# A change to a kernel

A Trainium2 kernel in raw Bass. Each change is traced through the code before it is run; then its result is given, and at the end why.

## The inputs

From the reference program:

~~~python
D_MODEL = 1024
BATCH = 1
SEQ = 256
DEPTH = 2
GRID_W = 64
CTX_LEN = 256
M_HEADS = 4
M_HEAD_DIM = 128
M_WIDTH = M_HEADS * M_HEAD_DIM
M_CHUNK = 128
M_CONV = 5
MLA_HEADS = 8
MLA_Q_RANK = 256
MLA_KV_RANK = 128
MLA_NOPE = 64
MLA_ROPE = 32
MLA_V = 64
MLA_QK = MLA_NOPE + MLA_ROPE
G_HEADS = 8
G_KV_HEADS = 2
G_HEAD_DIM = 64
N_BRANCH = 3
BRANCH_W = 512
D_FF = 2816
Q_BLOCK = 128
ROPE_THETA = 10000.0
EPS = 1e-6
IN_SPLITS = (M_WIDTH, M_WIDTH, M_WIDTH, M_WIDTH, 4 * M_HEADS,
             MLA_Q_RANK, MLA_KV_RANK, MLA_ROPE,
             G_HEADS * G_HEAD_DIM, G_KV_HEADS * G_HEAD_DIM, G_KV_HEADS * G_HEAD_DIM,
             N_BRANCH * D_MODEL)
D_IN = sum(IN_SPLITS)
kernel_name = 'hybrid_mlstm_mla_gqa_prefix_block'
_drawn_inputs = setup_inputs
def setup_inputs(seed: int = 0) -> dict:
    key = jax.random.key(seed)
    ks = jax.random.split(key, 24)
    f32 = jnp.float32
    D = D_MODEL
    def nrm(k, shape, scale):
        return jax.random.normal(k, shape, f32) * scale
    def gain(k, shape):
        return 1.0 + 0.02 * jax.random.normal(k, shape, f32)
    gk = jax.random.split(ks[8], 4)
    b_mgate = jnp.stack([
        nrm(gk[0], (DEPTH, M_HEADS), 0.1),
        jax.random.uniform(gk[1], (DEPTH, M_HEADS), f32, 3.0, 6.0),
        nrm(gk[2], (DEPTH, M_HEADS), 0.1),
        jax.random.uniform(gk[3], (DEPTH, M_HEADS), f32, 3.0, 6.0),
    ], axis=1)
    return {
        'x': nrm(ks[0], (BATCH, SEQ, D), 1.0),
        'c': nrm(ks[1], (BATCH, D), 1.0),
        'ctx': nrm(ks[2], (BATCH, CTX_LEN, D), 1.0),
        'c_ctx': nrm(ks[3], (D,), 1.0),
        'w_mod': nrm(ks[4], (DEPTH, D, 9 * D), 0.5 * D ** -0.5),
        'b_mod': nrm(ks[5], (DEPTH, 9 * D), 0.01),
        'g_norm': gain(ks[6], (DEPTH, 3, D)),
        'w_ffn_in': nrm(ks[7], (DEPTH, 2, D, 2 * D_FF), D ** -0.5),
        'w_ffn_out': nrm(ks[9], (DEPTH, 2, D_FF, D), D_FF ** -0.5),
        'w_in': nrm(ks[10], (DEPTH, D, D_IN), D ** -0.5),
        'b_mgate': b_mgate,
        'w_conv': nrm(ks[11], (DEPTH, M_CONV, 1, 2 * M_WIDTH), M_CONV ** -0.5),
        'g_mhead': gain(ks[12], (DEPTH, M_WIDTH)),
        'g_cq': gain(ks[13], (DEPTH, MLA_Q_RANK)),
        'g_ckv': gain(ks[14], (DEPTH, MLA_KV_RANK)),
        'w_uq': nrm(ks[15], (DEPTH, MLA_Q_RANK, MLA_HEADS * MLA_QK), MLA_Q_RANK ** -0.5),
        'w_ukv': nrm(ks[16], (DEPTH, MLA_KV_RANK, MLA_HEADS * (MLA_NOPE + MLA_V)), MLA_KV_RANK ** -0.5),
        'g_q_mla': gain(ks[17], (DEPTH, MLA_QK)),
        'g_k_mla': gain(ks[18], (DEPTH, MLA_QK)),
        'g_q_gqa': gain(ks[19], (DEPTH, G_HEAD_DIM)),
        'g_k_gqa': gain(ks[20], (DEPTH, G_HEAD_DIM)),
        'w_branch': nrm(ks[21], (DEPTH, N_BRANCH, BRANCH_W, D), BRANCH_W ** -0.5),
        'w_out': nrm(ks[22], (DEPTH, D, D), D ** -0.5),
    }
def setup_inputs(seed=0):
    import zlib
    import numpy as np
    out = dict(_drawn_inputs(seed))
    spreads = {}
    factors = {'b_mod': 5.123,
     'g_norm': 8.0,
     'g_mhead': 44.571,
     'g_cq': 8.0,
     'g_ckv': 8.0,
     'g_q_mla': 8.0,
     'g_k_mla': 8.0,
     'g_q_gqa': 8.0,
     'g_k_gqa': 8.0}
    for name, (base, spread) in spreads.items():
        noise = np.random.default_rng([zlib.crc32(name.encode()), seed]).standard_normal(out[name].shape)
        drawn = base * np.exp(spread * noise) if base else spread * noise
        out[name] = __import__('jax').numpy.asarray(drawn.astype(out[name].dtype))
    for name, factor in factors.items():
        out[name] = (out[name] * factor).astype(out[name].dtype)
    return out
~~~

## The kernel

This version passes the check below. Parts that the changes do not touch are left out, as marked.

~~~python
from contextlib import ExitStack
import concourse.bass as bass
import numpy as np
from concourse import mybir
D, T, DEPTH = 1024, 512, 2
CTX = 256
KT = D // 128
DFF = 2816
FT = DFF // 128
MH, MD, MW = 4, 128, 512
TAPS = 5
NT = T // 128
QR, KVR = 256, 128
AH, NOPE, ROPE, AV = 8, 64, 32, 64
AQK = NOPE + ROPE
GH, GKV, GD = 8, 2, 64
NBR, BW = 3, 512
EPS = 1e-6
THETA = 10000.0
GRID_W = 64
RING = 4
LOADS = 8
UNIT = 512
FILL = 0
AB = 4 * (1 - FILL)
NEG = -1e30
STATS = 2 * AH
CQ_, CK_, CV_, CO_ = 0, 512, 1024, 1536
CGATE = 2048
CCQ = CGATE + 4 * MH
CCKV = CCQ + QR
CKR = CCKV + KVR
CGQ = CKR + ROPE
CGK = CGQ + GH * GD
CGV = CGK + GKV * GD
CBG = CGV + GKV * GD
P_NORM, P_CONV = 0, 3 * KT
P_MH = P_CONV + TAPS * 2 * MH
P_CQ = P_MH + MH
P_CKV = P_CQ + QR // 128
P_QG, P_KG, P_QM, P_KM = P_CKV + 1, P_CKV + 2, P_CKV + 3, P_CKV + 4
P_ROWS = P_KM + 1
M_ROWS = 9 * KT
VECTORS = DEPTH * (5 + 6 + 1 + 4)
def tables():
    def rope(dim):
        quarter = dim // 4
        inv = np.float32(THETA) ** (-np.arange(quarter, dtype=np.float32) / np.float32(quarter))
        t = np.arange(T - CTX)
        rows, cols = (t // GRID_W).astype(np.float32), (t % GRID_W).astype(np.float32)
        ang = np.concatenate([rows[:, None] * inv, cols[:, None] * inv], -1).astype(np.float32)
        return np.cos(ang).T, np.sin(ang).T
    def full(dim, head, copies):
# ... lines 54 to 63 left out
        return (np.tile(cos, (copies, 1)), np.tile(sin, (copies, 1)),
# ... lines 65 to 67 left out
    s, t = np.arange(128)[:, None], np.arange(128)[None, :]
    parts["mask"] = np.concatenate([np.where(s <= t, 0.0, NEG), np.where(s >= t, 0.0, NEG)], 1)
    parts["ones"] = np.ones((128, 128))
    parts["sum1"], parts["sum2"] = np.zeros((128, 2 * STATS - 1)), np.zeros((128, 2 * STATS - 2))
    parts["sum1"][:, STATS - 1] = 1
    parts["sum2"][0:64, STATS - 2] = parts["sum2"][64:128, STATS - 1] = 1
    parts["spread"] = np.kron(np.eye(GH + 2 * GKV), np.ones((1, GD)))
    parts["cosg"], parts["sing"], parts["rotg"] = full(GD, GD, 2)
    parts["cosm"], parts["sinm"], parts["rotm"] = full(ROPE, AQK, 1)
    sel = np.zeros((16, 4, 36))
    for h in range(MH):
        sel[h, 0, h] = sel[2 * MH + h, 1, 32 + h] = 1
        sel[MH + h, 2, h] = sel[3 * MH + h, 3, 32 + h] = 1
    parts["sel"] = sel.reshape(16, -1)
    parts["comb"] = np.array([[1, 0], [0, 1], [1, 0], [0, 1]])
    at, width = {}, 0
    for name, a in parts.items():
        at[name] = (width, a.shape[0], a.shape[1])
        width += a.shape[1]
    out = np.zeros((128, width), np.float32)
    for name, a in parts.items():
        w, r, c = at[name]
        out[:r, w:w + c] = a
    return out, at
MODS = 9 * D // UNIT
EDGE, LOOPS = 3, 2
assert 2 * EDGE + LOOPS * LOADS == FT
def beside(l, f):
    if l == 0 and f == 0:
        return 3, MODS - 2 * LOOPS * 3, l
    if f == 1 and l < DEPTH - 1:
        return 4, 0, l + 1
    return 0, 0, l
def mod_first(l):
    return (0, beside(0, 0)[1]) if l == 0 else (2 * LOOPS * beside(l - 1, 1)[0], MODS - 2 * LOOPS * beside(l - 1, 1)[0])
def turn_units(groups):
    out = []
    for m in range(groups):
        out += ["ffn"] + [(m, k) for k in range(KT)] + ["ffn", "turn"]
    return out + ["ffn"] * (LOADS - 2 * groups)
def make_plan():
    plan, size, ends, place = {}, [], [], []
    def add(key, units, n_groups=1, width=UNIT, where=None):
        plan[key] = (len(size), len(ends))
        for _ in range(n_groups):
            size.extend([width] * (units // n_groups))
            ends.append(len(size))
            half = where if where is not None else 1 - place[-1][0] if place else 0
            place.append((half, sum(p[0] == half for p in place)))
    def merge(l, n, where=None):
        for og in range(2):
            add((l, "gate", og, n), KT, where=where)
            add((l, "branch", og, n), BW // 128, where=where)
    for l in range(DEPTH):
        add((l, "mod"), mod_first(l)[1] * KT, mod_first(l)[1])
        add((l, "in", 0), FT // 2 * KT, FT // 2)
        add((l, "out", 0), 2 * (FT + LOOPS * KT * beside(l, 0)[0]), 2)
        for name in ("q", "k", "v"):
            add((l, name), KT)
        add((l, "gates"), 1, 1, KT * 4 * MH)
        assert place[-1][0] == 0
        add((l, "cqkv"), KT, 1, QR + KVR)
        size.append(KT * ROPE)
        ends[-1] += 1
        add((l, "o"), KT)
        add((l, "uq", 0), 2, 1, 4 * AQK)
        add((l, "uq", 1), 2, 1, 4 * AQK)
        add((l, "kn"), 1)
        add((l, "kv"), 1)
        merge(l, 0, FILL)
        add((l, "gq"), KT)
        add((l, "gkv"), KT, 1, 2 * GKV * GD)
        merge(l, 1, FILL)
        merge(l, 2)
        add((l, "wout"), 2 * KT, 2)
        add((l, "in", 1), FT // 2 * KT, FT // 2)
        add((l, "out", 1), 2 * (FT + LOOPS * KT * beside(l, 1)[0]), 2)
    plan["end"] = (len(size), len(ends))
    return plan, size, ends, place
MERGE = [(og, name, k) for og in range(2)
         for name, units in (("gate", KT), ("gates out", 1), ("branch", BW // 128), ("branch out", 1))
         for k in range(units)]
def has_unit(step):
    return 0 <= step < len(MERGE) and "out" not in MERGE[step][1]
def build(nc, t, out, tab_at):
    fp32, f32r = mybir.dt.float32, mybir.dt.float32r
    ALU, ACT, AX = mybir.AluOpType, mybir.ActivationFunctionType, mybir.AxisListType
    plan, size, ends, place = make_plan()
    U = len(size)
    ctx = ExitStack()
    with ctx:
        def sb(name, shape, dt=fp32, where=ctx):
            return where.enter_context(nc.sbuf_tensor(name, shape, dt))
        sems = {}
        def sem(name):
            if name not in sems:
                sems[name] = ctx.enter_context(nc.semaphore(name))
            return sems[name]
        x = sb("x", [128, KT, T])
        h_hi = sb("h_hi", [128, KT, T], f32r)
        h_lo = sb("h_lo", [128, KT, T], f32r)
        w_raw = sb("w_raw", [128, LOADS, UNIT])
        w_hi = sb("w_hi", [128, RING, UNIT], f32r)
        w_lo = sb("w_lo", [128, RING, UNIT], f32r)
        tab = sb("tab", [128, t["tab"].shape[1]])
        cst = sb("cst", [128, 3])
# ... lines 174 to 183 left out
        s_fm = sb("s_fm", [128, 2 * KT])
        s4 = sb("s4", [128, KT, 4], f32r)
        y0h = y0l = None
        big = ExitStack()
        def region(stack, specs):
            return [sb(n, s, d, stack) for n, s, d in specs]
        sq, acc, t1, hn, mid_hi, mid_lo = region(big, [
            ("sq", [128, 2, T], fp32), ("acc", [128, T], fp32), ("t1", [128, 2, T], fp32), ("hn", [128, 2, T], fp32),
            ("mid_hi", [128, FT, T], f32r), ("mid_lo", [128, FT, T], f32r)])
        sil, mt, mrow = sq, t1, hn
        big.close()
        big = ExitStack()
        _, xin, vrow, mvrow = region(big, [("beside_hn", [128, 7, T], fp32), ("xin", [128, NT, D], fp32), ("vrow", [P_ROWS, DEPTH, 128], fp32),
                                        ("mvrow", [M_ROWS, DEPTH, 128], fp32)])
# ... lines 198 to 206 left out
        qk, vaug, R, RN, tok, hsn, dec, mprev, dlog = region(s1, [
            ("qk", [128, 2 * MH, T], fp32), ("vaug", [128, NT, MH, MD + 1], fp32),
            ("R", [36, 6, T], fp32), ("RN", [36, 5, T], fp32), ("tok", [128, 16, 36], fp32),
            ("hsn", [128, MH, NT, MD], fp32), ("dec", [128, 8, 4], fp32), ("mprev", [36, 5], fp32),
            ("dlog", [36, 4], fp32)])
# ... lines 212 to 230 left out
        def attention_scratch(stack, k):
            two = ExitStack()
            nsq, nrm = region(two, [(f"nsq{k}", [128, 2, T], fp32), (f"nrm{k}", [STATS, T], fp32)])
            two.close()
            rotated = [craw[:, i, :].rearrange("p (a n) -> p a n", a=2) for i in range(3)]
            pb, pt, mx, rs = region(stack, [
                (f"pb{k}", [128, 2, T], fp32), (f"pt{k}", [128, 2, NT, 128], fp32),
                (f"mx{k}", [128, 2, 2], fp32), (f"rs{k}", [128, 2, 8], fp32)])
            ob = krs[:, :].rearrange("p (h e) -> p h e", h=8)
            return [nsq, nrm, *rotated, pb, pt, ob, mx, rs]
# ... lines 241 to 254 left out
        ps = ctx.enter_context(nc.psum_tensor("ps", [128, 8, 512], fp32))
        def tb(name, rows=None):
            w, r, c = tab_at[name]
            return tab[0:r, w:w + c]
        ident = tb("ident")
        landed = [sem(f"landed{i}") for i in range(LOADS)]
        hi_done, lo_done = sem("hi_done"), sem("lo_done")
        unit_used = sem("unit_used")
        banks_free = [sem("banks_free0"), sem("banks_free1")]
        def freed(g):
            return banks_free[place[g][0]], place[g][1] + 1
        def bank(g):
            return 4 * place[g][0]
        def last_groups(g):
            return [max(b for b in range(g) if place[b][0] == half) for half in range(2)
                    if any(place[b][0] == half for b in range(g))]
        def norm_group(l, j):
            return plan[(l, "q") if j == 1 else (l, "in", j // 2)][1]
        def norm_banks(l, j):
            b = bank(norm_group(l, j))
            return b, 5 - b
        def first_col(l, only_latent):
            return CTX if l == DEPTH - 1 and only_latent else 0
        def streams(c0):
            return [(s, a, b) for s, a, b in ((1, 0, CTX), (0, CTX, T)) if a >= c0]
        class Chain:
            def __init__(self, eng, name):
                self.eng, self.order, self.counts = eng, sem(name), {}
            def __call__(self, ins, name=None):
                s = sem(name) if name else self.order
                key = name or "order"
                self.counts[key] = self.counts.get(key, 0) + 1
                ins.then_inc(s, 1)
                self.eng.wait_ge(s, self.counts[key])
        def scan_tile(d, j):
            return j if d == 0 else (1, 0, 3, 2)[j]
        def rope_setup(l, a):
            nsq, nrm, nxn, nco, nsi = scr[a][:5]
            cq = first_col(l, True)
            if a == 0:
                tiles = [(k96[:, h, :], 0, P_KM) for h in range(AH)] + [(q96[:, h, :], cq, P_QM) for h in range(AH)]
                return AQK, nxn, nco, nsi, tb("cosm"), tiles
            tiles = [(kg[:, i, :], 0, P_KG) for i in range(GKV)] + [(qg[:, i, :], cq, P_QG) for i in range(4)]
            return 128, nxn, nco, nsi, tb("cosg"), tiles
        def items(l):
            return [(qt, h) for qt in range(first_col(l, True) // 128, NT) for h in range(8)]
        def before(l, a):
            tiles = l * (2 * AH + 4 + GKV) + a * 2 * AH
            return tiles, sum(2 * len(items(p)) for p in range(l)) + a * len(items(l))
        def key_tiles(qt):
            return 2 if qt < 2 else NT
        def y0_bank(l, h):
            return 4 - bank(plan[l, "o"][1]) + h
        block = ctx.enter_context(nc.Block())
        @block.sync
        def _(sp):
# ... lines 311 to 313 left out
            def unit(u, src, shape=None, it=None, per=0):
                if u >= LOADS:
                    need = u - LOADS + 1
                    sp.wait_ge(lo_done, need if it is None else need + it * per)
                n = size[u]
                dst = w_raw[:, u % LOADS, 0:n]
                if shape:
                    dst = dst.rearrange(shape[0], **shape[1])
                sp.dma_start(dst, src).then_inc(landed[u % LOADS], 16)
            def ffn_loads(l, f):
                u0, _ = plan[l, "in", f]
# ... lines 325 to 332 left out
                for g in range(2):
# ... lines 334 to 338 left out
                    with sp.Fori(0, LOOPS) as i:
                        n = [s_ for s_ in turn_units(groups) if s_ != "turn"]
                        ffn_before = 0
                        for j, what in enumerate(n):
                            if what == "ffn":
                                unit(at + j, w[:, bass.ds(i * LOADS + (EDGE + ffn_before), 1), cols],
                                     ("p (a n) -> p a n", {"a": 1}), i, len(n))
                                ffn_before += 1
                            else:
                                m, k = what
                                col = (first + g * LOOPS * groups + m) * UNIT
                                unit(at + j, t["w_mod"][ml, k * 128:(k + 1) * 128,
                                                        bass.ds(i * (groups * UNIT) + col, UNIT)], None, i, len(n))
                    at += LOOPS * len(n)
                    for k in range(EDGE):
                        unit(at + k, w[:, FT - EDGE + k, cols])
            def in_units(l, key, col, width, **kw_):
                u0, _ = plan[(l,) + key]
                for k in range(KT):
                    unit(u0 + k, t["w_in"][l, k * 128:(k + 1) * 128, col:col + width], **kw_)
            def merge_loads(l, n):
                for og in range(2):
                    in_units(l, ("gate", og, n), CBG + n * D + og * 512, 512)
                    for k in range(BW // 128):
                        unit(plan[l, "branch", og, n][0] + k,
                             t["w_branch"][l, n, k * 128:(k + 1) * 128, og * 512:og * 512 + 512])
# ... lines 365 to 458 left out
        def _(act):
            A = nc.scalar.activation
            link = Chain(act, "act_order")
            pos = [0]
            def split(u, it=None, per=0):
                off = (lambda v, m: v if it is None else v + it * m)
                act.wait_ge(landed[u % LOADS], off(16 * (u // LOADS + 1), 16 * per // LOADS))
                if u >= RING:
                    act.wait_ge(unit_used, off(u - RING + 1, per))
                n = size[u]
                A(w_hi[:, u % RING, 0:n], w_raw[:, u % LOADS, 0:n], ACT.Copy).then_inc(hi_done, 1)
            def advance(n):
                for _ in range(n):
                    if pos[0] < U:
                        split(pos[0])
                    pos[0] += 1
            def wait_group(g, it=None, per=0):
                act.wait_ge(unit_used, ends[g] if it is None else ends[g] + it * (per * KT))
            def squares(l, j, tiles):
                m_ = 3 * l + j
                c0 = first_col(l, j == 2)
                g_prev = None if m_ == 0 else plan[(l - 1, "out", 1) if j == 0 else (l, "out", 0) if j == 1 else
                                                   (l, "wout")][1]
                for i in tiles:
                    if g_prev is None:
                        act.wait_ge(sem("x_ready"), NT)
                    elif i % 4 < 3:
                        act.wait_ge(sem("x_new"), 6 * (m_ - 1) + 3 * (i // 4) + i % 4 + 1)
                    else:
                        act.wait_ge(*freed(g_prev + i // 4))
                    if i >= 3:
                        act.wait_ge(sem("sq_added"), (KT - 1) * m_ + i - 2)
                    dst = acc[:, c0:T] if i == 0 else sq[:, i % 2, c0:T]
                    A(dst, x[:, i, c0:T], ACT.Square).then_inc(sem("sq"), 1)
# ... lines 493 to 507 left out
            def ffn(l, f):
                done = FT // 2 * (2 * l + f)
                c0 = first_col(l, f == 1)
                n = T - c0
                u0, g0 = plan[l, "in", f]
                def evac(b, g, it=None):
                    wait_group(g0 + b, it, 2)
                    s4_ = bank(g0 + b)
                    A(sil[:, :, 0:n], ps[:, s4_:s4_ + 2, 0:n], ACT.Silu).then_inc(sem("sil"), 1)
                    fs, fv = freed(g0 + b)
                    act.wait_ge(fs, fv if it is None else fv + it)
                    A(mid_hi[:, bass.ds(2 * g, 2) if it is not None else slice(2 * g, 2 * g + 2), 0:n],
                      mt[:, :, 0:n], ACT.Copy).then_inc(sem("mid_hi"), 1)
                advance(KT)
                evac(0, 0)
                with act.Fori(0, FT // 4) as i:
                    for b in (1, 2):
                        for j in range(KT):
                            split(pos[0] + (b - 1) * KT + j, i, 2 * KT)
                        evac(b, i * 2 + b, i)
                pos[0] += 2 * KT * (FT // 4)
                _, g0 = plan[l, "out", f]
                groups = beside(l, f)[0]
                for g in range(2):
                    last = (l, f, g) == (DEPTH - 1, 1, 1)
                    per = LOADS + groups * KT
                    advance(EDGE)
                    with act.Fori(0, LOOPS - last) as i:
                        j = 0
                        for what in turn_units(groups):
                            if what == "turn":
                                continue
                            split(pos[0] + j, i, per)
                            j += 1
                            if what != "ffn" and what[1] == KT - 1:
                                act.wait_ge(unit_used, pos[0] - RING + j + i * per)
                                A(mrow[0:4, 0, :], ps[0:4, 4 - bank(g0 + g), :], ACT.Copy).then_inc(sem("mod_rows"), 1)
                    pos[0] += (LOOPS - last) * per
                    if f == 0 and g == 1:
                        squares(l, 1, range(4))
                    advance(EDGE + last * per)
            def qk_norm(l, a, fill):
                P, xn, co, si, cos, tiles = rope_setup(l, a)
                nsq, nrm = scr[a][:2]
                tb_, ib_ = before(l, a)
                per, rows = (AQK, STATS) if a == 0 else (GD, 2 * len(tiles))
                if a == 0:
                    act.wait_ge(sem(f"kr_spread_{l}"), 1)
                for i, (dst, c0, _) in enumerate(tiles):
                    if i >= 2:
                        act.wait_ge(sem("qss"), tb_ + i - 1)
                    A(nsq[0:P, i % 2, c0:T], dst[:, c0:T], ACT.Square).then_inc(sem("qsq"), 1)
                    if i % 4 == 3:
                        next(fill, None)
                act.wait_ge(sem("qss"), tb_ + len(tiles))
                A(nrm[0:rows, :], ps[0:rows, AB, :], ACT.Sqrt, bias=cst[0:rows, 0:1],
                  scale=1.0 / per).then_inc(sem("qrms"), 1)
                next(fill, None)
                next(fill, None)
                for i in range(len(tiles)):
                    next(fill, None)
            def attention(l, a, fill):
                pb, pt, ob, mx, rs = scr[a][5:]
                tb_, ib_ = before(l, a)
                scale = (AQK if a == 0 else GD) ** -0.5
                its = items(l)
                def weights(i):
                    qt, h = its[i]
                    n = key_tiles(qt) * 128
                    act.wait_ge(sem("amax"), ib_ + i + 1)
                    A(pb[:, i % 2, 0:n], ps[:, AB + i % 2, 0:n], ACT.Exp, bias=mx[:, i % 2, 1:2], scale=scale,
                      accum_out=rs[:, qt % 2, h:h + 1]).then_inc(sem("aexp"), 1)
                def output(qt, n):
                    act.wait_ge(sem("aot"), ib_ // 8 + n + 1)
                    A(y_hi[1 + a][:, :, qt * 128:(qt + 1) * 128],
                      ps[:, AB + 2, :].rearrange("p (k n) -> p k n", n=128), ACT.Copy).then_inc(sem("ayh"), 1)
# ... lines 584 to 592 left out
            def merge_steps(l, n):
                n_q = T - first_col(l, True)
                for s_, (og, name, k) in enumerate(MERGE):
                    if has_unit(s_ - 1):
                        advance(1)
                    if name == "gates out":
# ... lines 599 to 603 left out
                        elif m > 2:
                            act.wait_ge(sem("gates_used"), 4 * l + m - 2)
                        A(sg[:, :, 0:n_q], ps[:, bank(g):bank(g) + 4, 0:n_q],
                          ACT.Sigmoid).then_inc(banks_free[place[g][0]], 1)
                    if n == NBR - 1 and (og, name, k) == (1, "gate", 3):
# ... lines 609 to 612 left out
            def merged(l, og, n_q):
                act.wait_ge(sem("gates_used"), 4 * l + 3 + og)
                A(g_hi[:, og * 4:og * 4 + 4, 0:n_q], mg[:, og * 4:og * 4 + 4, 0:n_q], ACT.Copy).then_inc(sem("g_hi"), 1)
# ... lines 616 to 620 left out
            act.wait_ge(sem("s_fm"), 1)
            A(s4[:, :, 0:2].rearrange("p k s -> p s k"), s_fm[:, :].rearrange("p (s k) -> p s k", s=2),
              ACT.Copy).then_inc(sem("s_hi"), 1)
            advance(RING)
            def x_start():
                for i in range(NT):
                    act.wait_ge(sem("x_t"), 2 + i)
                    b = 2 if i % 2 == 0 else 5
                    A(x[:, :, i * 128:(i + 1) * 128], ps[:, b:b + 2, :].rearrange("p a (k n) -> p (a k) n", n=128),
                      ACT.Copy).then_inc(sem("x_ready"), 1)
            for l in range(DEPTH):
                _, g0 = plan[l, "mod"]
                def mod_rows(it=None):
                    for b in range(2):
                        for j in range(KT):
                            split(pos[0] + b * KT + j, it, 2 * KT)
                        wait_group(g0 + 2 * (it is not None) + b, it, 2)
                        A(mrow[0:4, b, :], ps[0:4, bank(g0 + b), :], ACT.Copy).then_inc(banks_free[place[g0 + b][0]], 1)
                mod_rows()
                pos[0] += 2 * KT
                if l == 0:
# ... lines 642 to 644 left out
                if turns:
                    with act.Fori(0, turns) as i:
                        mod_rows(i)
                    pos[0] += turns * 2 * KT
                norm(l, 0)
                ffn(l, 0)
                squares(l, 1, range(4, KT))
                norm(l, 1)
                cq = first_col(l, True)
                act.wait_ge(sem(f"pads_{l}"), 1)
                for part, name in enumerate(("q", "k")):
# ... lines 656 to 660 left out
                    for i in range(4):
                        if part == 1:
                            act.wait_ge(sem(f"conv_{l}"), i + 1)
                        ins = A(cpad[:, i, s0:2, 2:2 + CTX],
                                ps[:, bank(g) + i, 0:T - c0].rearrange("p (s n) -> p s n", n=CTX), ACT.Copy)
                        ins.then_inc(banks_free[place[g][0]] if i == 3 else sem(f"cpad_{l}"), 1)
                    for i in range(4):
# ... lines 668 to 674 left out
                act.wait_ge(sem(f"mixer_filled_{l}"), 1)
                A(vaug[:, :, :, 0:MD], ps[:, bank(g):bank(g) + 4, :].rearrange("p t (h e) -> p t h e", h=MH),
                  ACT.Copy).then_inc(banks_free[place[g][0]], 1)
                advance(1)
                g = plan[l, "gates"][1]
                wait_group(g)
                A(gz[:, :], ps[0:16, bank(g), :], ACT.Copy).then_inc(banks_free[place[g][0]], 1)
                act.wait_ge(sem(f"rows_{l}"), 2)
                link(A(R[:, 4, :], R[:, 1, :], ACT.Abs))
# ... lines 684 to 686 left out
                def natural(q, src, **kw_):
                    A(RN[0:MH, q, :], src[0:MH, :], ACT.Exp, **{a: v[0:MH] if a == "bias" else v for a, v in kw_.items()})
                    return A(RN[32:36, q, :].rearrange("p (s n) -> p s n", s=2)[:, :, ::-1],
                             src[32:36, :].rearrange("p (s n) -> p s n", s=2), ACT.Exp,
                             **{a: v[32:36] if a == "bias" else v for a, v in kw_.items()})
# ... lines 692 to 702 left out
                g = plan[l, "cqkv"][1]
                b0 = bank(g)
                wait_group(g)
                link(A(craw[:, 0:2, cq:T], ps[:, b0:b0 + 2, 0:T - cq], ACT.Copy))
# ... lines 707 to 752 left out
                act.wait_ge(sem(f"hout_{l}"), MH)
                A(sigo[:, :, cq:T], ps[:, bank(g):bank(g) + 4, 0:T - cq], ACT.Sigmoid).then_inc(banks_free[place[g][0]], 1)
                for h in range(MH):
                    act.wait_ge(sem(f"yt_{l}"), h + 1)
# ... lines 757 to 773 left out
                wait_group(g)
                A(vm[:, :, :], ps[:, bank(g):bank(g) + 4, :], ACT.Copy).then_inc(banks_free[place[g][0]], 1)
                act.wait_ge(*freed(g))
                fill = merge_steps(l, 0)
# ... lines 778 to 784 left out
                wait_group(g)
                A(qg[:, :, cq:T], ps[:, bank(g):bank(g) + 4, 0:T - cq], ACT.Copy).then_inc(banks_free[place[g][0]], 1)
                advance(KT)
                g = plan[l, "gkv"][1]
# ... lines 789 to 813 left out
        def _(dve):
            V = nc.vector
            link = Chain(dve, "dve_order")
            pos = [0]
            def split(u, it=None, per=0):
                n = size[u]
                dve.wait_ge(hi_done, u + 1 if it is None else u + 1 + it * per)
                V.tensor_tensor(w_lo[:, u % RING, 0:n], w_raw[:, u % LOADS, 0:n],
                                w_hi[:, u % RING, 0:n].bitcast(fp32), ALU.subtract).then_inc(lo_done, 1)
            def advance(n):
                for _ in range(n):
                    if pos[0] < U:
                        split(pos[0])
                    pos[0] += 1
            def add_squares(l, j, tiles):
                m_ = 3 * l + j
                c0 = first_col(l, j == 2)
                for i in tiles:
                    if i:
                        dve.wait_ge(sem("sq"), KT * m_ + i + 1)
                        link(V.tensor_tensor(acc[:, c0:T], acc[:, c0:T], sq[:, i % 2, c0:T], ALU.add), "sq_added")
# ... lines 835 to 855 left out
            def mod_copy(l, a, b, bank_):
                copied[0] += b - a
                dve.wait_ge(sem("mod_t"), copied[0])
                at = slice(a * 4, b * 4)
                link(V.tensor_copy(modt[:, at, :], ps[:, bank_, a * 8:b * 8].rearrange("p (a s) -> p a s", s=2)),
                     "mod_copied")
# ... lines 862 to 875 left out
            def residual(l, m, g0, c0, gate, j=None):
# ... lines 877 to 886 left out
                if j is not None:
                    add_squares(l, j, [4 * m + 3])
            def ffn(l, f):
                done = FT // 2 * (2 * l + f)
                c0 = first_col(l, f == 1)
                n = T - c0
                u0, g0 = plan[l, "in", f]
                def evac(b, g, it=None):
                    off = (lambda v: v if it is None else v + it * 2)
                    s4_ = bank(g0 + b)
                    dve.wait_ge(sem("sil"), off(done + b + 1))
                    if b:
                        dve.wait_ge(sem("mid"), off(done + b))
                    V.tensor_tensor(mt[:, :, 0:n], ps[:, s4_ + 2:s4_ + 4, 0:n], sil[:, :, 0:n],
                                    ALU.mult).then_inc(banks_free[place[g0 + b][0]], 1)
                    dve.wait_ge(sem("mid_hi"), off(done + b + 1))
                    at = bass.ds(2 * g, 2) if it is not None else slice(2 * g, 2 * g + 2)
                    V.tensor_tensor(mid_lo[:, at, 0:n], mt[:, :, 0:n], mid_hi[:, at, 0:n].bitcast(fp32),
                                    ALU.subtract).then_inc(sem("mid"), 1)
# ... lines 906 to 938 left out
                def normed(i):
                    dst, c0, row = tiles[i]
                    dve.wait_ge(sem("qspread"), tb_ + i + 1)
                    if i >= 2:
                        dve.wait_ge(sem("qcos"), tb_ + i - 1)
                        dve.wait_ge(sem("qsin"), tb_ + i - 1)
                    if c0 < CTX:
                        V.scalar_tensor_tensor(out=dst[:, 0:CTX], in0=dst[:, 0:CTX], scalar=prm[0:P, l, row:row + 1],
                                               in1=ps[0:P, AB + i % 2, 0:CTX], op0=ALU.mult, op1=ALU.mult)
                    V.scalar_tensor_tensor(out=xn[0:P, i % 2, :], in0=dst[:, CTX:T], scalar=prm[0:P, l, row:row + 1],
                                           in1=ps[0:P, AB + i % 2, CTX:T], op0=ALU.mult,
                                           op1=ALU.mult).then_inc(sem("qn"), 1)
# ... lines 951 to 972 left out
                def maxima(i):
                    n = key_tiles(its[i][0]) * 128
                    dve.wait_ge(sem("asc"), ib_ + i + 1)
                    link(V.reduce_max(mx[:, i % 2, 0:1], ps[:, AB + i % 2, 0:n], AX.X))
                    V.tensor_scalar(mx[:, i % 2, 1:2], mx[:, i % 2, 0:1], -scale, None, ALU.mult).then_inc(sem("amax"), 1)
                def divide(qt, last_item):
                    dve.wait_ge(sem("apv"), ib_ + last_item + 1)
                    link(V.reciprocal(rs[:, qt % 2, :], rs[:, qt % 2, :]))
                    V.tensor_tensor(ob[:, :, :], ps[:, AB + 3, :].rearrange("p (h e) -> p h e", h=8),
                                    rs[:, qt % 2, :].rearrange("p (h a) -> p h a", a=1).to_broadcast([128, 8, 64]),
                                    ALU.mult).then_inc(sem("aob"), 1)
                def output(qt, n):
                    dve.wait_ge(sem("ayh"), ib_ // 8 + n + 1)
                    cols = slice(qt * 128, (qt + 1) * 128)
                    V.tensor_tensor(y_lo[1 + a][:, :, cols], ps[:, AB + 2, :].rearrange("p (k n) -> p k n", n=128),
                                    y_hi[1 + a][:, :, cols].bitcast(fp32), ALU.subtract).then_inc(sem("ay"), 1)
# ... lines 989 to 1006 left out
                def weighted(og):
                    g = plan[l, "branch", og, n][1]
                    src = ps[:, bank(g):bank(g) + 4, 0:n_q]
                    dst, gates = mg[:, og * 4:og * 4 + 4, 0:n_q], sg[:, :, 0:n_q]
                    dve.wait_ge(unit_used, ends[g])
                    dve.wait_ge(*freed(plan[l, "gate", og, n][1]))
                    V.tensor_tensor(gates if n else dst, src, gates, ALU.mult).then_inc(banks_free[place[g][0]], 1)
                    if n:
                        dve.wait_ge(*freed(g))
                        link(V.tensor_tensor(dst, dst, gates, ALU.add), "gates_used")
                def low(og):
                    dve.wait_ge(sem("g_hi"), 2 * l + og + 1)
                    V.tensor_tensor(g_lo[:, og * 4:og * 4 + 4, 0:n_q], mg[:, og * 4:og * 4 + 4, 0:n_q],
                                    g_hi[:, og * 4:og * 4 + 4, 0:n_q].bitcast(fp32), ALU.subtract).then_inc(sem("g"), 1)
# ... lines 1021 to 1035 left out
            V.tensor_tensor(s4[:, :, 2:4].rearrange("p k s -> p s k"), s_fm[:, :].rearrange("p (s k) -> p s k", s=2),
                            s4[:, :, 0:2].rearrange("p k s -> p s k").bitcast(fp32), ALU.subtract).then_inc(sem("s4"), 1)
            advance(RING)
            for l in range(DEPTH):
# ... lines 1040 to 1104 left out
                def chunks(row):
                    return R[:, row, :].rearrange("p (j n) -> p j n", n=128)
                def spread(ap):
                    return ap.to_broadcast([36, NT, 128])
# ... lines 1109 to 1229 left out
                norm(l, 2)
                ffn(l, 1)
        @block.tensor
        def _(pe):
            M = nc.tensor.matmul
            TR = nc.tensor.transpose
            def all_free(g):
                for b in last_groups(g):
                    pe.wait_ge(*freed(b))
            def banks(g, it=None, per=0):
                v = place[g][1]
                if v:
                    pe.wait_ge(banks_free[place[g][0]], v if it is None else v + it * per)
                return bank(g)
            def ready(u, it=None, per=0):
                pe.wait_ge(lo_done, u + 1 if it is None else u + 1 + it * per)
                return u % RING
            def passes(dst, pairs, first, final, **kw_):
                for i, (a, b) in enumerate(pairs):
                    ins = M(dst, a, b, start=first and i == 0, stop=final and i == len(pairs) - 1, **kw_)
                return ins
            def three(w, r):
                return ((w[0], r[0]), (w[0], r[1]), (w[1], r[0]))
            def weight(slot, a, b):
                return w_hi[:, slot, a:b], w_lo[:, slot, a:b]
            def tiles4(b0, slot, rhs, n, first, final, count=4, width=128):
                for m in range(count):
                    ins = passes(ps[0:width, b0 + m, 0:n], three(weight(slot, m * width, (m + 1) * width), rhs),
                                 first, final)
                return ins
            def h_rhs(k, c0):
                return h_hi[:, k, c0:T], h_lo[:, k, c0:T]
            def feature_group(key, g, c0, norm_no=None, count=4):
                u0 = plan[key][0]
                b0 = banks(g)
                for k in range(KT):
                    if norm_no is not None:
                        pe.wait_ge(sem("h"), KT * norm_no + k + 1)
                    ins = tiles4(b0, ready(u0 + k), h_rhs(k, c0), T - c0, k == 0, k == KT - 1, count)
                    if k < KT - 1 or key[1] == "cqkv":
                        ins.then_inc(unit_used, 1)
                return ins
# ... lines 1272 to 1289 left out
            def ffn(l, f):
                done = FT // 2 * (2 * l + f)
                c0 = first_col(l, f == 1)
                n = T - c0
                u0, g0 = plan[l, "in", f]
                def group(b, first, it=None):
                    b0 = banks(g0 + b, it, 1)
                    for k in range(KT):
                        if first:
                            pe.wait_ge(sem("h"), KT * (3 * l + 2 * f) + k + 1)
                        slot = ready(u0 + b * KT + k, it, 2 * KT)
                        ins = tiles4(b0, slot, h_rhs(k, c0), n, k == 0, k == KT - 1)
                        if k < KT - 1:
                            ins.then_inc(unit_used, 1)
                    finish(ins, g0 + b)
                group(0, True)
                with pe.Fori(0, FT // 4) as i:
                    for b in (1, 2):
                        group(b, False, i)
                u0, g0 = plan[l, "out", f]
                groups, first, ml = beside(l, f)
                for g in range(2):
                    b0 = banks(g0 + g)
                    if g == 0:
                        pe.wait_ge(sem("mid"), done + FT // 2)
                    def unit(u, k, it=None, per=0):
                        slot = ready(u, it, per)
                        kk = k if it is None else bass.ds(it * LOADS + k, 1)
                        return tiles4(b0, slot, (mid_hi[:, kk, 0:n], mid_lo[:, kk, 0:n]), n,
                                      k == 0, it is None and k == FT - 1)
                    if groups and g:
                        pe.wait_ge(sem("mod_copied"), mod_copies[0])
                    for k in range(EDGE):
                        unit(u0 + k, k).then_inc(unit_used, 1)
                    u0 += EDGE
                    per = LOADS + groups * KT
                    free = 4 - b0
                    with pe.Fori(0, LOOPS) as i:
                        j = f_ = 0
                        for what in turn_units(groups):
                            if what == "ffn":
                                unit(u0 + j, EDGE + f_, i, per).then_inc(unit_used, 1)
                                f_ += 1
                            elif what == "turn":
                                pe.wait_ge(sem("mod_rows"), rows_before[0] + m + 1 + i * groups)
                                at = (first + g * LOOPS * groups + m) * 8
                                for q in range(4):
                                    ins = M(ps[:, free + 2, bass.ds(i * (8 * groups) + (at + 2 * q), 2)],
                                            mrow[0:4, 0, q * 128:(q + 1) * 128], tb("comb"), start=True, stop=True)
                                ins.then_inc(sem("mod_t"), 1)
                                continue
                            else:
                                m, k = what
                                if (m, k) == (0, 0):
                                    pe.wait_ge(*freed(g0 + g - 1))
                                slot = ready(u0 + j, i, per)
                                M(ps[0:4, free, :], s4[:, k, :], w_hi[:, slot, :], start=k == 0, stop=False)
                                M(ps[0:4, free, :], s4[:, k, :], w_lo[:, slot, :], start=False,
                                  stop=k == KT - 1).then_inc(unit_used, 1)
                            j += 1
                    u0 += LOOPS * per
                    rows_before[0] += LOOPS * groups
                    if groups:
                        mod_copies[0] += 1
                    for k in range(EDGE):
                        ins = unit(u0 + k, FT - EDGE + k)
                        if k < EDGE - 1:
                            ins.then_inc(unit_used, 1)
                    u0 += EDGE
                    finish(ins, g0 + g)
                if groups:
                    pe.wait_ge(sem("mod_copied"), mod_copies[0])
            def qk_norm_attend(l, a, g_next, fill):
                P, xn, co, si, cos, tiles = rope_setup(l, a)
                nsq = scr[a][0]
                pb, pt, ob = scr[a][5:8]
                tb_, ib_ = before(l, a)
                nrm = scr[a][1]
                rot = tb("rotm" if a == 0 else "rotg")
                rows = STATS if a == 0 else 2 * len(tiles)
                all_free(g_next)
                for i, (_, c0, _) in enumerate(tiles):
                    at = STATS - 1 - i if a == 0 else STATS - 2 - 2 * i
                    pe.wait_ge(sem("qsq"), tb_ + i + 1)
                    M(ps[0:rows, AB, c0:T], tb("sum1" if a == 0 else "sum2")[0:P, at:at + rows], nsq[0:P, i % 2, c0:T],
                      start=i == 0, stop=i == len(tiles) - 1).then_inc(sem("qss"), 1)
                    if i % 4 == 3:
                        next(fill, None)
                next(fill, None)
                next(fill, None)
                def spread(i):
                    c0 = tiles[i][1]
                    if i >= 2:
                        pe.wait_ge(sem("qn"), tb_ + i - 1)
                    row = ident[0:rows, i:i + 1].to_broadcast([rows, P]) if a == 0 else \
                        tb("spread")[:, i * 128:(i + 1) * 128]
                    M(ps[0:P, AB + i % 2, c0:T], row, nrm[0:rows, c0:T], start=True, stop=True)\
                        .then_inc(sem("qspread"), 1)
# ... lines 1388 to 1400 left out
                def scores(i):
                    qt, h = its[i]
                    n = key_tiles(qt) * 128
                    if i >= 2:
                        pe.wait_ge(sem("aexp"), ib_ + i - 1)
                    cols = slice(qt * 128, (qt + 1) * 128)
                    if a == 0:
                        q_, k_ = q96[:, h, cols], k96[:, h, 0:n]
                    else:
                        r = slice(64 * (h % 2), 64 * (h % 2) + 64)
                        q_, k_ = qg[r, h // 2, cols], kg[r, h // 4, 0:n]
                    M(ps[:, AB + i % 2, 0:n], q_, k_, start=True, stop=True).then_inc(sem("asc"), 1)
                def turned(i):
                    pe.wait_ge(sem("aexp"), ib_ + i + 1)
                    if i:
                        pe.wait_ge(sem("apt"), ib_ + i)
                    if i % 8 == 1 and i > 8:
                        pe.wait_ge(sem("ay"), ib_ // 8 + i // 8)
                    for kt in range(key_tiles(its[i][0])):
                        c = slice(kt * 128, (kt + 1) * 128)
                        ins = TR(ps[:, AB + 2, c], pb[:, i % 2, c], ident)
                    ins.then_inc(sem("atr"), 1)
                def values(i):
                    qt, h = its[i]
                    pe.wait_ge(sem("apt"), ib_ + i + 1)
                    if h == 0 and i:
                        pe.wait_ge(sem("aob"), ib_ // 8 + i // 8)
                    for kt in range(key_tiles(qt)):
                        v = vm[:, kt, h * AV:(h + 1) * AV] if a == 0 else vg[:, kt, h // 4 * GD:(h // 4 + 1) * GD]
                        ins = M(ps[:, AB + 3, h * 64:(h + 1) * 64], pt[:, i % 2, kt, :], v, start=kt == 0,
                                stop=kt == key_tiles(qt) - 1)
                    ins.then_inc(sem("apv"), 1)
                def turn_output(n):
                    pe.wait_ge(sem("aob"), ib_ // 8 + n + 1)
                    for q in range(4):
                        ins = TR(ps[:, AB + 2, q * 128:(q + 1) * 128],
                                 ob[:, 2 * q:2 * q + 2, :].rearrange("p h e -> p (h e)"), ident)
                    ins.then_inc(sem("aot"), 1)
                scores(0)
                scores(1)
                for i, (qt, h) in enumerate(its):
                    turned(i)
                    if i + 2 < len(its):
                        scores(i + 2)
# ... lines 1445 to 1452 left out
            def merge_steps(l, n):
                cq = first_col(l, True)
                for s_, (og, name, k) in enumerate(MERGE):
                    if has_unit(s_):
                        u0, g = plan[l, name, og, n]
                        b0 = banks(g) if k == 0 else bank(g)
                        rhs = (h_hi, h_lo) if name == "gate" else (y_hi[n], y_lo[n])
                        tiles4(b0, ready(u0 + k), (rhs[0][:, k, cq:T], rhs[1][:, k, cq:T]), T - cq,
                               k == 0, not has_unit(s_ + 1)).then_inc(unit_used, 1)
                    yield
            def finish(ins, g):
                ins.then_inc(unit_used, 1)
            pe.wait_ge(sem("tab_in"), 16)
            pe.wait_ge(sem("s_act"), 1)
            TR(ps[:, 0, 0:2 * KT], s_act[:, :], ident[0:2 * KT, 0:2 * KT]).then_inc(sem("x_t"), 1)
            pe.wait_ge(sem("s4"), 1)
            def x_start():
                pe.wait_ge(sem("x_in"), 16 * NT)
                for i in range(NT):
                    b = 2 if i % 2 == 0 else 5
                    if i >= 2:
                        pe.wait_ge(sem("x_ready"), i - 1)
                    for k in range(KT):
                        ins = TR(ps[:, b + k // 4, k % 4 * 128:(k % 4 + 1) * 128], xin[:, i, k * 128:(k + 1) * 128],
                                 ident)
                    ins.then_inc(sem("x_t"), 1)
            def vector_start():
                pe.wait_ge(sem("x_ready"), NT)
                pe.wait_ge(sem("vectors_in"), 16 * VECTORS)
                for l in range(DEPTH):
                    TR(ps[:, 2, l * P_ROWS:(l + 1) * P_ROWS], vrow[:, l, :], ident[0:P_ROWS, 0:P_ROWS])
                    ins = TR(ps[:, 3, l * M_ROWS:(l + 1) * M_ROWS], mvrow[:, l, :], ident[0:M_ROWS, 0:M_ROWS])
                ins.then_inc(sem("vec_t"), 1)
            for l in range(DEPTH):
                cq = first_col(l, True)
                n_q = T - cq
                u0, g0 = plan[l, "mod"]
                def turn(b, j):
                    for q in range(4):
                        at = slice(j * 8 + 2 * q, j * 8 + 2 * q + 2) if isinstance(j, int) else bass.ds(j * 8 + 2 * q, 2)
                        ins = M(ps[:, 7, at], mrow[0:4, b, q * 128:(q + 1) * 128], tb("comb"),
                                start=True, stop=True)
                    return ins
                def mod_pair(u, g, j, it=None):
                    for b in range(2):
                        b0 = banks(g + b, it, 1)
                        for k in range(KT):
                            slot = ready(u + b * KT + k, it, 2 * KT)
                            M(ps[0:4, b0, :], s4[:, k, :], w_hi[:, slot, :], start=k == 0, stop=False)
                            M(ps[0:4, b0, :], s4[:, k, :], w_lo[:, slot, :], start=False,
                              stop=k == KT - 1).then_inc(unit_used, 1)
                    for b in range(2):
                        fs, fv = freed(g + b)
                        pe.wait_ge(fs, fv if it is None else fv + it)
                        turn(b, j + b).then_inc(sem("mod_t"), 1)
                all_free(g0)
                first, count = mod_first(l)
# ... lines 1510 to 1518 left out
                norm_stats(l, 0)
                ffn(l, 0)
                norm_stats(l, 1)
                for name, c0 in (("q", cq), ("k", 0)):
# ... lines 1523 to 1526 left out
                for k in range(KT):
                    slot = ready(u0 + k)
                    for tt in range(NT):
                        c = slice(tt * 128, (tt + 1) * 128)
                        ins = passes(ps[:, b0 + tt, :], three((h_hi[:, k, c], h_lo[:, k, c]), weight(slot, 0, 512)),
                                     k == 0, k == KT - 1)
                    if k < KT - 1:
# ... lines 1534 to 1536 left out
                b0 = banks(g)
                slot = ready(u0)
                for k in range(KT):
                    ins = passes(ps[0:16, b0, :], three(weight(slot, k * 16, (k + 1) * 16), h_rhs(k, 0)),
                                 k == 0, k == KT - 1)
                finish(ins, g)
# ... lines 1543 to 1699 left out
_INS = ["x", "c", "ctx", "c_ctx", "w_mod", "b_mod", "g_norm", "w_ffn_in", "w_ffn_out", "w_in", "b_mgate", "w_conv",
        "g_mhead", "g_cq", "g_ckv", "w_uq", "w_ukv", "g_q_mla", "g_k_mla", "g_q_gqa", "g_k_gqa", "w_branch", "w_out"]
def kernel(**inputs):
# ... lines 1703 to 1707 left out
    for name, a in [(n, np.ascontiguousarray(inputs[n])) for n in _INS] + [("tab", table)]:
        arrays[f"in_{name}"] = a
        t[name] = nc.dram_tensor(f"in_{name}", a.shape, mybir.dt.from_np(a.dtype), kind="ExternalInput").ap()
    out = nc.dram_tensor("out", (1, T - CTX, D), mybir.dt.float32, kind="ExternalOutput").ap()
# ... lines 1712 to 1715 left out
~~~

## The check

Each version is built for the chip and then run in the instruction-level simulator with its race detector on. The run must end, and the outputs must be finite and agree with the reference within bounds. A version can fail by a data race, a semaphore race, a deadlock, NaN or inf, wrong values, a read of memory that it has not written, or a refusal by the build. The simulator fills memory that was never written with NaN and refuses most reads of bytes that still belong to an earlier tile.

## Change 1, to the kernel above

~~~diff
--- before.py
+++ after.py
@@ -101,10 +101,11 @@
 def mod_first(l):
     return (0, beside(0, 0)[1]) if l == 0 else (2 * LOOPS * beside(l - 1, 1)[0], MODS - 2 * LOOPS * beside(l - 1, 1)[0])
 def turn_units(groups):
-    out = []
-    for m in range(groups):
-        out += ["ffn"] + [(m, k) for k in range(KT)] + ["ffn", "turn"]
-    return out + ["ffn"] * (LOADS - 2 * groups)
+    out, each = [], groups * KT // LOADS
+    for c in range(LOADS):
+        units = [divmod(u, KT) for u in range(c * each, (c + 1) * each)]
+        out += units + ["ffn"] + ["turn"] * any(k == KT - 1 for _, k in units)
+    return out
 def make_plan():
     plan, size, ends, place = {}, [], [], []
     def add(key, units, n_groups=1, width=UNIT, where=None):
@@ -541,7 +542,7 @@
                             j += 1
                             if what != "ffn" and what[1] == KT - 1:
                                 act.wait_ge(unit_used, pos[0] - RING + j + i * per)
-                                A(mrow[0:4, 0, :], ps[0:4, 4 - bank(g0 + g), :], ACT.Copy).then_inc(sem("mod_rows"), 1)
+                                A(mrow[0:4, 0, :], ps[0:4, 4 - bank(g0 + g) + what[0] % 2, :], ACT.Copy).then_inc(sem("mod_rows"), 1)
                     pos[0] += (LOOPS - last) * per
                     if f == 0 and g == 1:
                         squares(l, 1, range(4))
@@ -1325,12 +1326,14 @@
                     per = LOADS + groups * KT
                     free = 4 - b0
                     with pe.Fori(0, LOOPS) as i:
-                        j = f_ = 0
+                        j = f_ = turned = 0
                         for what in turn_units(groups):
                             if what == "ffn":
                                 unit(u0 + j, EDGE + f_, i, per).then_inc(unit_used, 1)
                                 f_ += 1
                             elif what == "turn":
+                                m = turned
+                                turned += 1
                                 pe.wait_ge(sem("mod_rows"), rows_before[0] + m + 1 + i * groups)
                                 at = (first + g * LOOPS * groups + m) * 8
                                 for q in range(4):
@@ -1343,8 +1346,8 @@
                                 if (m, k) == (0, 0):
                                     pe.wait_ge(*freed(g0 + g - 1))
                                 slot = ready(u0 + j, i, per)
-                                M(ps[0:4, free, :], s4[:, k, :], w_hi[:, slot, :], start=k == 0, stop=False)
-                                M(ps[0:4, free, :], s4[:, k, :], w_lo[:, slot, :], start=False,
+                                M(ps[0:4, free + m % 2, :], s4[:, k, :], w_hi[:, slot, :], start=k == 0, stop=False)
+                                M(ps[0:4, free + m % 2, :], s4[:, k, :], w_lo[:, slot, :], start=False,
                                   stop=k == KT - 1).then_inc(unit_used, 1)
                             j += 1
                     u0 += LOOPS * per
~~~

### Trace

1. Hunks in order.
- `turn_units`: changes the order of the interleaved stream. It feeds the sync loads, the ACT loop and the PE loop (slots of `w_raw`, `w_hi`, `w_lo`).
- ACT: reads bank `4 - bank(g0 + g) + what[0] % 2` into `mrow[0:4, 0, :]` and increments `mod_rows`.
- PE: `turned` supplies `m` at a "turn".
- PE: the modulation matmuls write bank `free + m % 2`, partitions 0:4.

2. Lists by hand, with `LOADS` = 8, `KT` = 8 and `each` = groups.
- groups = 0: every range is empty and `any` is False, giving eight "ffn" and no turn, as before.
- groups = 3: c=0 (0,0)(0,1)(0,2) ffn; c=1 (0,3)(0,4)(0,5) ffn; c=2 (0,6)(0,7)(1,0) ffn turn; c=3 (1,1)..(1,3) ffn; c=4 (1,4)..(1,6) ffn; c=5 (1,7)(2,0)(2,1) ffn turn; c=6 (2,2)..(2,4) ffn; c=7 (2,5)(2,6)(2,7) ffn turn. That is 24 units, 8 ffn and 3 turns.
- groups = 4: a group ends at each odd c, with its turn in the same chunk. That is 32 units, 8 ffn and 4 turns.
The per-trip counts are 32 and 40, equal to `per`. Both are multiples of 8 and 4, so slots repeat per trip, and `make_plan` counts only totals.

3. Do loads and consumers agree on which unit is which? Sync filters "turn" and enumerates j. PE advances `j` for all but a turn (`continue`). ACT skips turns and advances `j`. All units have size `UNIT`. Sync uses `EDGE + ffn_before`, PE uses `EDGE + f_`, and each reaches 8. The weight column uses m and k from the same pair. The three streams match index for index.

4. Does the turn use the right `m`? Under groups = 3 the first turn follows (1,0), so a leftover `m` would be 1. The lines `m = turned` and `turned += 1` give 0, 1, 2, and the next unit rebinds `m` by `m, k = what`. The `mod_rows` thresholds are `rows_before + 1, 2, 3 + 3i`, and columns are `(first + g*6 + m)*8 + 24i`. The counter is set inside the Fori body, so each trip uses the same constants. `mod_t` still rises once per group, as `mod_copy` counts.

5. Does ACT copy a finished row? ACT runs RING = 4 units ahead after its initial `advance(RING)`, so `pos[0] - RING` is the logical first unit. For (0,7) with groups = 3, the logical index is 9 and j after increment is 10. The wait is for first + 10 + 32i, the count including unit 9. Its increment sits on the `w_lo` matmul with `stop=k == KT - 1`. The Trainium skill's TensorE page says matmuls complete in program order, so the row is complete.

6. PSUM while ACT reads. During the copy of row 0 in bank `free`, PE may run (1,0), which writes `free+1`, then ffn in `b0..b0+3`, the other half. Row 1 lies in `free+1`, and during its copy (2,0) and (2,1) write `free`. Was row 0 read by then? The turn in c=2 waited `mod_rows` ≥ 1, which is the completion of that ACT copy. The last row, m=2, sits in `free`, and the next trip's (0,0) writes `free` too. Between them stands the turn of c=7 with its wait for the third row. The next trip's (1,0) writes `free+1`, whose reader was awaited in c=5. With groups = 4 every turn precedes the next group altogether. The bank choice on ACT uses `what[0] % 2`, the same parity.

7. In this loop `mrow` has only index 0 in use. Can ACT overwrite row m before PE has read it? ACT writes row 1 after `unit_used` covers (1,7) in c=5; turn 0 stands in c=2 ahead of it on PE, so in-order completion places its `mrow` reads first. Row 2 at c=7 follows turn 1 in c=5. Row 0 of the next trip, at c=2, follows turn 2 at c=7. No overtaking remains.

8. Accumulation bits. `start=k == 0` clears bank `free + m % 2` for partitions 0-31. The unread neighbouring row is in the other bank, the turn writes `free+2`, and the ffn sums use the other half. By the PSUM page of the Trainium skill a clear covers one bank, so no open sum loses its bits. Each bank's group starts with its own k=0.

9. Is `free+1` vacant at the start? At (0,0) PE waits `freed(g0 + g - 1)`. For g=0 that is the last input group, whose DVE multiply reads banks +2 and +3 after `sil`, ACT's read of +0 and +1; its increment therefore covers all four. For g=1 it is the residual of g0. Its body is partly left out, but `squares` treats tiles 0..2 as announced by `x_new` and tile 3 by `freed(g_prev + i // 4)`, so the last of four releases the half. Those are ordered DVE reads, and +1 precedes the final one. Width is 512 fp32, one bank; the largest index is 4+2.

10. Earlier placement: (0,0) now comes before any ffn in the loop, so the wait on `freed` falls after EDGE = 3 units instead of 4. Could DVE need the fourth before its residual? The DVE loop is left out. At the end of g=0 it has split four units of g=1. Even if `advance(EDGE)` of g=1 preceded the residual, it would split logical 4, 5, 6. ACT's splits of those need counts for units 0, 1, 2, which PE issues before the loop. No printed line makes the residual depend on the fourth unit. For g=0, PE already waited `mid` = done + 11 before EDGE, so the release is past.

11. Could PE's turn starve? After (0,7), index 9, PE needs indices 10 and 11. ACT has split through index 13 before its copy, in `split(pos[0] + j, i, per)`. Its own wait there is for unit 9 used, and sync's load of 13 needs `lo_done` only for 5. DVE follows `hi_done` without needing the turn. So the copy happens and the turn proceeds. For (1,7), index 20, the following (2,0), (2,1) and ffn are 21..23; the split has reached 24. At (2,7), index 30, the ffn is 31. None lies beyond the split front.

12. Leaving the loop: the last turn waited for the final row, so `free` and `free+1` are read. At g=1 PE waits `mod_copied` before overwriting `free+2` through `b0`. After ffn the same wait precedes `norm_stats`. For the final (1,1,1) group, groups = 0, so ACT's shortened loop and `advance(EDGE + last * per)` still total the same.

13. Weighing: no fault emerged. The riskiest new access is the PE write of (2,0) into `free` and its counterpart (1,0) in `free+1` during ACT's copy. It is closed by `free + m % 2` together with the turn's `mod_rows` wait. The residual doubt is the hidden DVE order around the earlier `freed` wait. The forecast is a pass.

Verdict before the run: it passes the check (chance of passing: 92 in 100).

### Result

The version passed the check.

## Why change 1 passed

A near version failed with a data race:

~~~text
PsumBankConflict: PSUM bank conflict (core 0): Activation READ(ps) and the earlier PE WRITE(ps) both use PSUM bank 0, partitions 0-31, and nothing orders them: the earlier instruction is PE instruction #1299 and engine Activation is only synchronized with PE instructions through #1297.
Prior Instruction I-12798 :  PE Matmult out=[dt.float32@ps_set:[[4096, 4], [1, 512]]] in=[dt.float32r@w_lo_set+512:[[2048, 128], [1, 512]], dt.float32r@s4_set:[[32, 128], [1, 4]]] start_tensor_calc=False stop_tensor_calc=False tile_size=(128, 32) tile_position=(0, 0)  update:S[unit_used]++1
[cut]
~~~

From that version to this one:

~~~diff
--- before.py
+++ after.py
@@ -543,5 +543,5 @@
                             if what != "ffn" and what[1] == KT - 1:
                                 act.wait_ge(unit_used, pos[0] - RING + j + i * per)
-                                A(mrow[0:4, 0, :], ps[0:4, 4 - bank(g0 + g), :], ACT.Copy).then_inc(sem("mod_rows"), 1)
+                                A(mrow[0:4, 0, :], ps[0:4, 4 - bank(g0 + g) + what[0] % 2, :], ACT.Copy).then_inc(sem("mod_rows"), 1)
                     pos[0] += (LOOPS - last) * per
                     if f == 0 and g == 1:
@@ -1347,6 +1347,6 @@
                                     pe.wait_ge(*freed(g0 + g - 1))
                                 slot = ready(u0 + j, i, per)
-                                M(ps[0:4, free, :], s4[:, k, :], w_hi[:, slot, :], start=k == 0, stop=False)
-                                M(ps[0:4, free, :], s4[:, k, :], w_lo[:, slot, :], start=False,
+                                M(ps[0:4, free + m % 2, :], s4[:, k, :], w_hi[:, slot, :], start=k == 0, stop=False)
+                                M(ps[0:4, free + m % 2, :], s4[:, k, :], w_lo[:, slot, :], start=False,
                                   stop=k == KT - 1).then_inc(unit_used, 1)
                             j += 1
~~~

The riskiest place is the three-group list. The new `turn_units` issues (1,0) in the same chunk as (0,7), before the turn that waits for `mod_rows`. ACT's copy of row 0 waits only for the `unit_used` of (0,7), so PE may write (1,0) during that copy.

The passing version sends (1,0) to `free + m % 2`, the other bank, and ACT reads with the same parity, `what[0] % 2`. Row 2 returns to `free`, but PE meets it only after the first turn has waited for row 0's copy. The turn closing each trip guards the next one.

The near version kept one bank. Its message has ACT synchronized through PE #1297 while #1299 writes bank 0, partitions 0-31, from `w_lo` with start and stop False. Two matmuls past (0,7)'s last is the `w_lo` matmul of (1,0). The slot agrees: the units before the first FFN's output group are whole multiples of 8, and 3 + 10 = 13 gives slot 1, the printed `w_lo_set+512`. The message also prints `s4_set` without an offset, which is k = 0, and bank 0 is `free` in the first half of that FFN, so the pair is this one.

The rule comes from the message and from the PSUM page: two engines may not touch one bank and quadrant unordered. With one bank, (1,0) would also overwrite row 0 itself.

The trace in hindsight. The forecast was right. Step 6 decided it: it named (1,0) running during row 0's copy, put it in `free+1`, and found the turn waits that protect each reuse of a bank. Steps 5 and 11 counted correctly: (0,7) is index 9, its wait is 10 past the loop's start, and ACT has split through 13. Steps 9 and 10 rested on left-out DVE residual and loop code; the pass settles for the simulator that the second bank is vacant at (0,0) and that the earlier `freed` wait does not deadlock. It settles nothing about the chip.

To carry over. When interleaved work is regrouped so that a new accumulation can start before the wait covering the previous result's reader, list the order by hand and check that the new group writes another PSUM bank, and that a wait on the old reader precedes each return to its bank.
